# A change to a kernel

A Trainium2 kernel in raw Bass. Each change is traced through the code before it is run; then its result is given, and at the end why.

## The inputs

From the reference program:

~~~python
D_MODEL = 1024
BATCH = 1
SEQ = 256
DEPTH = 1
MEM_LEN = 256
N_BRANCH = 3
MIX_W = D_MODEL // 2
CONV_K = 3
SB_HEADS = 8
SB_HEAD_DIM = MIX_W // SB_HEADS
SB_BLOCK = 128
RET_HEADS = 4
RET_HEAD_DIM = MIX_W // RET_HEADS
RET_CHUNK = 128
XA_HEADS = 4
XA_HEAD_DIM = D_MODEL // XA_HEADS
D_FF = 4 * D_MODEL
ROPE_BASE = 10000.0
EPS = 1e-6
SPLIT_POINTS = tuple(MIX_W * i for i in range(1, 11))
IN_COLS = 10 * MIX_W + N_BRANCH * D_MODEL
DEPTH_2 = 2
N_A_LAYERS = DEPTH_2 // 2
N_B_LAYERS = DEPTH_2 - N_A_LAYERS
DN_ALPHA = (2 * DEPTH_2) ** 0.25
DN_BETA = (8 * DEPTH_2) ** -0.25
SSD_EXPAND = 2
SSD_D_INNER = SSD_EXPAND * D_MODEL
SSD_HEAD_DIM = 64
SSD_N_HEADS = SSD_D_INNER // SSD_HEAD_DIM
SSD_N_GROUPS = 8
SSD_HEADS_PER_GROUP = SSD_N_HEADS // SSD_N_GROUPS
SSD_D_STATE = 128
SSD_CONV = 4
SSD_CHUNK = 128
SSD_GN = SSD_N_GROUPS * SSD_D_STATE
SSD_CONV_DIM = SSD_D_INNER + 2 * SSD_GN
SSD_IN_DIM = 2 * SSD_D_INNER + 2 * SSD_GN + SSD_N_HEADS
SSD_DT_MIN = 0.001
def setup_inputs(seed=0):
    out = dict(first_inputs(seed))
    for name, value in second_inputs(seed + 1).items():
        if name != "x":
            out[name + "_2"] = value
    return out
def setup_inputs(seed=0):
    import zlib
    import numpy as np
    out = dict(_drawn_inputs(seed))
    spreads = {}
    factors = {'b_gate': 8.0,
     'conv_b': 5.17,
     'ret_norm_g': 8.0,
     'norm_xa_g': 8.0,
     'norm_mem_g': 8.0,
     'norm_mlp_g': 3.18,
     'ssd_conv_b_2': 5.761,
     'ssd_D_2': 3.034,
     'ssd_norm_g_2': 7.69,
     'kv_norm_g_2': 8.0,
     'q_norm_g_2': 8.0,
     'ffn_conv_b_2': 6.644}
    for name, (base, spread) in spreads.items():
        noise = np.random.default_rng([zlib.crc32(name.encode()), seed]).standard_normal(out[name].shape)
        drawn = base * np.exp(spread * noise) if base else spread * noise
        out[name] = __import__('jax').numpy.asarray(drawn.astype(out[name].dtype))
    for name, factor in factors.items():
        out[name] = (out[name] * factor).astype(out[name].dtype)
    return out
~~~

## The kernel

This version passes the check below. Parts that the changes do not touch are left out, as marked.

~~~python
import math
from contextlib import ExitStack
import concourse.bass as bass
import numpy as np
from concourse import mybir
F32 = mybir.dt.float32
F32R = mybir.dt.float32r
I32 = mybir.dt.int32
ALU = mybir.AluOpType
ACT = mybir.ActivationFunctionType
AX_X = mybir.AxisListType.X
P = 128
T = 256
NT = T // P
D = 1024
KD = D // P
MIX = D // 2
SB_HEADS, SB_DIM = 8, 64
RET_HEADS, RET_DIM = 4, 128
XA_HEADS, XA_DIM = 4, 256
D_FF = 4 * D
INNER = 2 * D
SSD_HEADS, SSD_P, SSD_GROUPS = 32, 64, 8
XBC = INNER + 2 * SSD_GROUPS * P
MLA_HEADS, NOPE, ROPE = 8, 128, 64
# ... lines 26 to 30 left out
TRI = 3 * P
SLOTS = 5
# ... lines 33 to 36 left out
SSD_UNITS, SSD_PER_UNIT = 16, 4
SSD_RING = 6
LEAD, LEAD_K = 2 * 256 + SSD_HEADS, (3, 3, 2)
BC_ORDER = (6, 7, 0, 1, 2, 3, 4, 5)
def ssd_steps():
    steps = [("none", 0)] * SSD_PER_UNIT
# ... lines 43 to 59 left out
    last = groups - 1
# ... lines 61 to 63 left out
C_IDENT, C_TRI, C_BIG, C_MASK, C_INVF, C_END = 0, 128, 256, 384, 768, 800
# ... lines 65 to 91 left out
class Plan:
    def __init__(self):
        self.units, self.at = [], {}
        self.drains, self.fills = [0] * 8, [0] * 8
        self.use = {}
# ... lines 97 to 99 left out
        self.at[key] = len(self.units)
        self.units.append((w.rearrange("(k p) n -> p k n", p=P)[:, k0:k0 + kt, c0:c0 + n], kt, n))
    def gemm(self, key, unit, bank=None):
# ... lines 103 to 105 left out
        self.use[key] = (bank, self.drains[bank], ("unit", self.at[unit]))
# ... lines 107 to 109 left out
        self.use[key] = (bank, self.drains[bank], ("fill", self.fills[bank]))
# ... lines 111 to 113 left out
        bank, self.turn = self.turn, (self.turn + 1) % 4
# ... lines 115 to 117 left out
        self.use[key] = (bank, self.drains[bank], (signal, value))
        self.drains[bank] += 1
    def sums(self, name, last, banks):
# ... lines 121 to 148 left out
def plan(w):
# ... lines 150 to 153 left out
    SQ, SK, SV, RET, CB, CC, CH, GATE = (MIX * j for j in (3, 4, 5, 6, 0, 1, 2, 10))
# ... lines 155 to 379 left out
def build(nc, w, out):
    plan_ = plan(w)
    use, at, units = plan_.use, plan_.at, plan_.units
    ctx = ExitStack()
    with ctx:
        def sb(name, shape, dt=F32):
            return ctx.enter_context(nc.sbuf_tensor(name, shape, dt))
        def sem(name):
            return ctx.enter_context(nc.semaphore(name))
# ... lines 389 to 392 left out
        h_both = sb("h_both", [P, 2, KD, T], F32R)
        h_hi, h_lo = h_both[:, 0], h_both[:, 1]
        r_hi, r_lo = sb("r_hi", [P, KD, T], F32R), sb("r_lo", [P, KD, T], F32R)
        cst = sb("cst", [P, C_END])
        pv = sb("pv", [P, 5 * P])
        row_dt, row_alog, row_d = sb("row_dt", [P, SSD_HEADS]), sb("row_alog", [P, SSD_HEADS]), sb("row_d", [P, SSD_HEADS])
        row_kv, row_q = sb("row_kv", [P, KV_RANK]), sb("row_q", [P, Q_RANK])
        rows = sb("rows", [P, 2, D])
        xn = sb("xn", [P, NT, D])
        bn = sb("bn", [P, 8, 2, 6])
        mv = sb("mv", [P, 8, 2])
        msq, ms, rstd, mhalf = (sb(n, [P, 8]) for n in ("msq", "ms", "rstd", "mhalf"))
        inv_ms = sb("inv_ms", [P, NT])
        nmx, rsum, rinv = (sb(n, [P, 2, 2]) for n in ("nmx", "rsum", "rinv"))
        ang, turns = sb("ang", [P, NT, 32]), sb("turns", [P, NT, 32])
        pos_i, pos_f = sb("pos_i", [P, NT], I32), sb("pos_f", [P, NT])
        cosm, sinm = sb("cosm", [P, NT, 32]), sb("sinm", [P, NT, 32])
# ... lines 410 to 418 stand in the diff
            n = int(np.prod(shape))
            assert off + n <= ARENA, (off, n)
            v = arena[:, off:off + n]
            if len(shape) == 2:
                v = v.rearrange("p (a b) -> p a b", a=shape[0])
            return v
        ident, tri, mask3, invf = cst[:, C_IDENT:C_TRI], cst[:, C_TRI:C_BIG], cst[:, C_MASK:C_INVF], cst[:, C_INVF:C_END]
        big2 = cst[:, C_BIG:C_MASK].unsqueeze(1).to_broadcast([P, 2, P])
# ... lines 427 to 449 left out
        xs = room(8320, NT, D)
# ... lines 451 to 457 left out
        fcv = [[room(5200 + 512 * (2 * b + x), 2, T) for x in range(2)] for b in range(2)]
        bcT, xsN, szN = room(0, 16, T), room(4096, NT, INNER), room(8192, NT, INNER)
        spad = [room(12288 + 520 * b, 2, T + 4) for b in range(2)]
# ... lines 461 to 467 stand in the diff
        qrT, krT, krN = room(9600, 4, T), room(6144, 2, T), room(10880, NT, P)
        mss = [room(11136 + TRI * b, TRI) for b in range(2)]
        mp = [room(11904 + TRI * b, TRI) for b in range(2)]
        mpT = [room(12672 + TRI * b, TRI) for b in range(2)]
        rtmp = room(13440, 4, 256)
        ftN = room(8192, NT, LEAD)
        psum = ctx.enter_context(nc.psum_tensor("psum", [P, 8, 512], F32))
        bank = [psum[:, i, :] for i in range(8)]
        landed = [sem(f"landed{i}") for i in range(SLOTS)]
        hi_split, lo_split = sem("hi_split"), sem("lo_split")
        hi_begun = sem("hi_begun")
        unit_used = sem("unit_used")
        bank_summed = sem("bank_summed")
        filled = [sem(f"filled{i}") for i in range(8)]
        drained = [sem(f"drained{i}") for i in range(8)]
        x_in = [sem(f"x_in{t}") for t in range(NT)]
        ident_in = sem("ident_in")
        cst_in, cst_a_in, pv_in = sem("cst_in"), sem("cst_a_in"), sem("pv_in")
        mem_in, small_in, pos_in = sem("mem_in"), sem("small_in"), sem("pos_in")
        row_in = [sem(f"row_in{s}") for s in range(2)]
        act_step, dve_step = sem("act_step"), sem("dve_step")
        pool_step = sem("pool_step")
        x_hi = sem("x_hi")
        conv_lo, merged_lo, up_lo, f_lo, f_tap = (sem(n) for n in ("conv_lo", "merged_lo", "up_lo", "f_lo", "f_tap"))
        g_mix_in, squared = sem("g_mix_in"), sem("squared")
        x_scaled = [sem(f"x_scaled{t}") for t in range(NT)]
        first_in, first_hi, zeroed = sem("first_in"), sem("first_hi"), sem("zeroed")
        ms_ready, rstd_ready = sem("ms_ready"), sem("rstd_ready")
        normed = sem("normed")
        row_landed = [sem(f"row_landed{i}") for i in range(SSD_RING)]
        rows_stored, row_masked, s_exp = sem("rows_stored"), sem("row_masked"), sem("s_exp")
        sb_ln, sb_l_ready, sb_exp, sb_a_ready, sb_av = (sem(n) for n in ("sb_ln", "sb_l_ready", "sb_exp", "sb_a_ready", "sb_av"))
        q_rot, rg_sig, ret_out, merged_done = (sem(n) for n in ("q_rot", "rg_sig", "ret_out", "merged_done"))
        xa_max, xa_p, up_sq = sem("xa_max"), sem("xa_p"), sem("up_sq")
# ... lines 502 to 507 stand in the diff
        sin_arg, sin_done, stored = (sem(n) for n in ("sin_arg", "sin_done", "stored"))
        block = ctx.enter_context(nc.Block())
        def view(buf, kt, n):
            return buf[:, 0:kt * n].rearrange("p (k n) -> p k n", k=kt)
        def wait_bank(eng, key):
            b, _, (kind, n) = use[key]
            if kind == "unit":
                eng.wait_ge(unit_used, n + 1)
            elif kind == "fill":
                eng.wait_ge(filled[b], n + 1)
            else:
                eng.wait_ge({"sb_av": sb_av, "ssd_y": ssd_y, "m_o": m_o, "bank_summed": bank_summed}[kind], n)
            return bank[b]
        def wait_drained(eng, key):
            b, n, _ = use[key]
            eng.wait_ge(drained[b], n + 1)
        def wait_w(eng, h):
            if h % 4 == 3:
                wait_drained(eng, ("CB", h // 4))
# ... lines 527 to 532 left out
        for u, (src, kt, n) in enumerate(units):
            pieces = 1 if len(src.shape) == 3 else kt
            landings.append(16 * pieces + (landings[u - SLOTS] if u >= SLOTS else 0))
        group_power = []
        @block.sync
        def _(sp):
            x_tiles = w["x"][0].rearrange("(t p) n -> p t n", p=P)
            sp.dma_start(xn[:, 0, :], x_tiles[:, 0, :]).then_inc(x_in[0], 16)
            def decay_row(h):
# ... lines 542 to 553 stand in the diff
            for u, (src, kt, n) in enumerate(units):
                for h in rows_at.get(u, ()):
                    decay_row(h)
                if u == 1:
# ... lines 558 to 563 left out
                if u >= SLOTS:
                    sp.wait_ge(unit_used, u - SLOTS + 1)
                dst = view(raw[u % SLOTS], kt, n)
                if len(src.shape) == 3:
                    sp.dma_start(dst, src).then_inc(landed[u % SLOTS], 16)
                    continue
                for k in range(kt):
                    sp.dma_start(dst[:, k, :].rearrange("p (h c) -> p h c", h=src.shape[2]), src[:, k]).then_inc(landed[u % SLOTS], 16)
# ... lines 572 to 578 left out
        def _(pool):
            def row(slot, vector):
                pool.dma_start(rows[:, slot, :], vector.partition_broadcast(P)).then_inc(row_in[slot], 16)
# ... lines 582 to 629 left out
            after_norm(1)
            row(1, w["final_g"])
            rsqrt_tiles()
            after_norm(2)
            row(0, w["ln_mix_g_2"][0])
            rsqrt_tiles()
            after_norm(3)
            pool.wait_ge(cum_row, 1)
            pool.dma_start(decay_rows[:, :], crow[:, :]).then_inc(rows_stored, 16)
# ... lines 639 to 645 stand in the diff
                    group_power.append(powers[0])
            rsqrt(4)
            group_power.append(powers[0])
            pool.wait_ge(ssd_y, SSD_HEADS)
# ... lines 650 to 666 left out
        def _(act):
            A = nc.scalar.activation
            steps, parts, nxt = [0], [0], [0]
            def mark(ins):
                ins.then_inc(act_step, 1)
                steps[0] += 1
            def chain(ins):
                mark(ins)
                act.wait_ge(act_step, steps[0])
            def split(u):
                _, kt, n = units[u]
                act.wait_ge(landed[u % SLOTS], landings[u])
                A(whi[u % SLOTS][:, 0:kt * n], raw[u % SLOTS][:, 0:kt * n], ACT.Copy).then_inc(hi_split, 1)
# ... lines 680 to 683 left out
            def hi_half(i):
# ... lines 685 to 687 left out
                A(whi[s][:, c], raw[s][:, c], ACT.Copy).then_inc(hi_split if i else hi_begun, 1)
                nxt[0] += i
            def part(dst, src):
                A(dst, src, ACT.Copy).then_inc(x_hi, 1)
# ... lines 692 to 694 left out
            def copy_bank(dst, key, src):
                b = wait_bank(act, key)
                A(dst, src(b), ACT.Copy).then_inc(drained[use[key][0]], 1)
# ... lines 698 to 700 left out
            def scaled_part_bank(dst, key, col):
                b = wait_bank(act, key)
                for ct in range(2):
                    A(dst[:, ct, :], b[:, T * ct:T * ct + T], ACT.Copy, scale=pv[:, col + ct:col + ct + 1]).then_inc(x_hi, 1)
                    parts[0] += 1
            act.dma_start(xn[:, 1, :], w["x"][0].rearrange("(t p) n -> p t n", p=P)[:, 1, :]).then_inc(x_in[1], 16)
            act.dma_start(ident, w["constants"][:, C_IDENT:C_TRI]).then_inc(ident_in, 16)
# ... lines 708 to 711 left out
            A(whi[0][:, 0:UNIT // 2], raw[0][:, 0:UNIT // 2], ACT.Copy).then_inc(first_hi, 1)
            act.wait_ge(rstd_ready, NT)
            for c in range(2):
                A(xs[:, 1, 512 * c:512 * c + 512], xn[:, 1, 512 * c:512 * c + 512], ACT.Copy, scale=rstd[:, 1:2]).then_inc(x_scaled[1], 1)
            act.wait_ge(landed[0], 16)
            A(whi[0][:, UNIT // 2:], raw[0][:, UNIT // 2:], ACT.Copy).then_inc(hi_split, 1)
# ... lines 718 to 723 left out
            for name in ("sq", "sk"):
                for j in range(2):
# ... lines 726 to 728 left out
                    else:
                        b = wait_bank(act, (name, j))
                        A(skT[0][0:64, 2 * j:2 * j + 2, :], pair(b)[0:64], ACT.Copy)
                        A(skT[1][64:P, 2 * j:2 * j + 2, :], pair(b)[64:P], ACT.Copy).then_inc(drained[use[(name, j)][0]], 1)
# ... lines 733 to 743 left out
            for k in range(14):
                if k:
                    hi()
                if k < SB_HEADS:
# ... lines 748 to 751 left out
                    A(t_, t_, ACT.Ln, bias=1.0).then_inc(sb_ln, 1)
                if k == 0:
                    hi()
                if 1 <= k <= SB_HEADS:
                    wait_drained(act, ("bet", k - 1))
                    a = sb_a[(k - 1) % 2]
                    A(a, a, ACT.Exp).then_inc(sb_exp, 1)
# ... lines 759 to 773 left out
            for n in range(3):
                for hf in range(2):
                    for g in range(3):
# ... lines 777 to 781 left out
                        if g < 2:
# ... lines 783 to 788 left out
                            A(sig[g][:, 1, :], b[:, T:2 * T], ACT.Sigmoid, bias=pv[:, col + 1:col + 2])\
                                .then_inc(drained[use[("gate", n, hf, g)][0]], 1)
# ... lines 791 to 817 left out
            for k in range(XA_HEADS + 3):
# ... lines 819 to 823 left out
                if 1 <= k <= XA_HEADS:
                    i = k - 1
                    b = wait_bank(act, ("xs", i))
                    act.wait_ge(xa_max, i + 1)
                    for t in range(NT):
                        e = A(xp[i % 2][:, t, :], b[:, T * t:T * t + T], ACT.Exp, bias=nmx[:, i % 2, t:t + 1],
                              scale=XA_DIM ** -0.5, accum_out=rsum[:, i % 2, t:t + 1])
                    e.then_inc(drained[use[("xs", i)][0]], 1)
# ... lines 832 to 840 left out
            def low_copy(dst, keys):
# ... lines 842 to 844 left out
                A(dst, psum[:, b0:b0 + 2, T:2 * T], ACT.Copy).then_inc(low_out, 1)
            def mlp_group(g):
                if g == MLP_GROUPS - 1:
                    b = wait_bank(act, ("up", g))
                    A(up_r[g % 3], pair(b), ACT.Relu).then_inc(drained[use[("up", g)][0]], 1)
# ... lines 850 to 854 left out
                A(r_hi[:, 2 * (g % 3):2 * (g % 3) + 2, :], up_s[g % 3], ACT.Copy).then_inc(x_hi, 1)
# ... lines 856 to 880 left out
            act.wait_ge(dt_sum, 1)
            chain(A(dtv[:, :, :], dtb[:, :, :], ACT.Abs))
            chain(A(dtv[:, :, :], dtv[:, :, :], ACT.Exp, scale=-1.0))
            A(dtv[:, :, :], dtv[:, :, :], ACT.Ln, bias=1.0).then_inc(dt_log, 1)
            act.wait_ge(small_in, 96)
            A(expa[:, :], row_alog[:, :], ACT.Exp).then_inc(dt_log, 1)
# ... lines 887 to 892 left out
            def xs_copy(j):
                copy_bank(xsN[:, :, 256 * j:256 * j + 256], ("xsN", j), pair)
            for m in range(16):
# ... lines 896 to 904 left out
                for ct in range(2):
                    A(scv[m % 2][:, ct, :], b[:, T * ct:T * ct + T], ACT.Identity, scale=pv[:, 96 + tile + ct:97 + tile + ct],
                      bias=pv[:, 520 + tile + ct:521 + tile + ct])
                A(spad[m % 2][:, :, 3:3 + T], pair(b), ACT.Copy).then_inc(drained[use[key][0]], 1)
                if m >= 10:
                    xs_copy(m - 10)
# ... lines 911 to 916 stand in the diff
                    for g in range(2):
                        y = yN[q % 2][:, t, 256 * g:256 * g + 256]
                        A(y, y, ACT.Copy, scale=rstd[:, 2 * t + g:2 * t + g + 1]).then_inc(y_done, 1)
# ... lines 920 to 927 stand in the diff
                        if u in (2, 4, 6, 8):
                            for t in range(NT):
                                key, c = ("zz", u // 2 - 1, t), MIX * (u // 2 - 1)
                                b = wait_bank(act, key)
                                A(szN[:, t, c:c + MIX], b[:, :], ACT.Tanh, scale=0.5).then_inc(z_tanh, 1)
                        if u < SSD_UNITS - 1:
                            hi_half(0)
                    if (u, n) == (0, 3):
                        decay(0)
# ... lines 937 to 942 stand in the diff
                            group_norm(h // 8 - 1)
                    if what == "scale":
                        for i in range(2):
# ... lines 946 to 954 left out
            def ffn_first(layer, g, x):
# ... lines 956 to 971 left out
                if direct:
                    A(fpad[p_][x][:, :, 2:2 + T], pair(b), ACT.Copy).then_inc(drained[use[("fu", layer, g, x)][0]], 1)
# ... lines 974 to 978 left out
            def ffn_part(layer, g):
                act.wait_ge(f_prod, 11 * layer + g + 1)
                A(r_hi[:, 2 * (g % 4):2 * (g % 4) + 2, :], fcv[g % 2][0], ACT.Copy).then_inc(x_hi, 1)
# ... lines 982 to 1052 left out
            A(krT[64:P, 1, :], b[64:P, 0:T], ACT.Copy).then_inc(drained[use[("latk", 1)][0]], 1)
# ... lines 1054 to 1082 left out
        def _(dve):
            V = nc.vector
            steps, parts, nxt, powers = [0], [0], [0], [0]
            lows = [0]
            def mark(ins):
                ins.then_inc(dve_step, 1)
                steps[0] += 1
            def chain(ins):
                mark(ins)
                dve.wait_ge(dve_step, steps[0])
# ... lines 1093 to 1102 left out
            def lo_piece(i):
# ... lines 1104 to 1106 left out
                ins = V.tensor_tensor(wlo[s][:, c], raw[s][:, c], whi[s][:, c].bitcast(F32), ALU.subtract)
# ... lines 1108 to 1110 left out
            def lo_half(i):
                if nxt[0] < n_units:
# ... lines 1113 to 1115 left out
                    else:
                        dve.wait_ge(hi_begun, nxt[0] - at[("zz", 0, 0)] - 1)
                    s, c = nxt[0] % SLOTS, slice(kt * n // 2 * i, kt * n // 2 * (i + 1))
                    ins = V.tensor_tensor(wlo[s][:, c], raw[s][:, c], whi[s][:, c].bitcast(F32), ALU.subtract)
# ... lines 1120 to 1135 left out
            def scaled_part_bank(lo_, hi_, key, tile, col):
# ... lines 1137 to 1139 left out
                for ct in range(2):
                    ins = V.scalar_tensor_tensor(lo_[:, tile + ct, :], b[:, T * ct:T * ct + T], pv[:, col + ct:col + ct + 1],
# ... lines 1142 to 1146 left out
            def done(key):
                return drained[use[key][0]]
# ... lines 1149 to 1206 left out
            def layer_norm(name, uses, alpha=ALPHA, lo_name=None, rms=False, piece=None):
# ... lines 1208 to 1215 left out
                def finish(t, after=None):
# ... lines 1217 to 1220 left out
                    def weigh(c):
                        key = name(c, t)
                        x_, b = xn[:, t, halves[c]], bank[use[key][0]][:, :]
                        if rms:
                            ins = V.tensor_tensor(x_, b, rows[:, 1, halves[c]], ALU.mult)
                        else:
                            ins = V.scalar_tensor_tensor(x_, b, mv[:, t, 0:1], rows[:, 0, halves[c]], ALU.subtract, ALU.mult)
                        ins.then_inc(done(key), 1)
                    def scale(c):
# ... lines 1230 to 1281 left out
            for i, half_rounded in enumerate((first_hi, hi_split)):
                dve.wait_ge(half_rounded, 1)
                c = slice(UNIT // 2 * i, UNIT // 2 * (i + 1))
                ins = V.tensor_tensor(wlo[0][:, c], raw[0][:, c], whi[0][:, c].bitcast(F32), ALU.subtract)
# ... lines 1286 to 1316 left out
            for k in range(14):
# ... lines 1318 to 1358 left out
                if k in (10, 11):
                    x_ = rN[k - 10]
                    for t in range(NT):
# ... lines 1362 to 1373 left out
                        dve.wait_ge(dve_step, steps[0])
                        V.tensor_tensor(x_[:, t, :], ropet[:, 0, :], ropet[:, 1, :], ALU.add).then_inc(q_rot, 1)
                if k in (12, 13):
                    j = k - 12
                    b = wait_bank(dve, ("cb", j))
                    V.tensor_tensor(ccT[j], ccT[j], pair(b), ALU.mult).then_inc(done(("cb", j)), 1)
                    part(r_lo[:, 2 * j:2 * j + 2, :], ccT[j], r_hi[:, 2 * j:2 * j + 2, :]).then_inc(conv_lo, 1)
            step = 0
            for n in range(3):
                for hf in range(2):
                    for g in range(3):
                        lo()
                        head = step - 2
                        if 0 <= head < RET_HEADS:
                            b = wait_bank(dve, ("rs", head))
                            V.tensor_tensor(rsT[head % 2], b[:, 0:TRI], ca[:, A_D3 + TRI * head:A_D3 + TRI * (head + 1)], ALU.mult)\
                                .then_inc(done(("rs", head)), 1)
                        if step == 6:
# ... lines 1392 to 1395 left out
                            dve.wait_ge(dve_step, steps[0])
# ... lines 1397 to 1399 left out
                        if step == 7:
                            wait_inverse(ret_inverse)
                            for t in range(NT):
# ... lines 1403 to 1406 left out
                                ins.then_inc(done(("ro", t)), 1)
# ... lines 1408 to 1414 left out
                        if step == 9:
                            dve.wait_ge(dve_step, steps[0])
# ... lines 1417 to 1421 left out
                        if g == 2:
                            for j in range(2):
# ... lines 1424 to 1430 left out
                                V.tensor_tensor(m if n == 0 else scaled[j], pair(b), sig[j], ALU.mult).then_inc(done(key), 1)
# ... lines 1432 to 1460 left out
            for k in range(XA_HEADS + 3):
# ... lines 1462 to 1464 left out
                if 1 <= k <= XA_HEADS:
                    i = k - 1
                    b = wait_bank(dve, ("xs", i))
# ... lines 1468 to 1471 left out
                    wait_drained(dve, ("xs", i))
# ... lines 1473 to 1480 left out
            def xa_sum(c, tiles):
                for t in tiles:
                    key, x_ = ("wxo", c, t), xn[:, t, halves[c]]
                    b = wait_bank(dve, key)
                    V.tensor_tensor(x_, x_, b[:, :], ALU.add).then_inc(done(key), 1)
# ... lines 1486 to 1500 left out
            def mean_squares():
                xa_stats(1)
                dve.wait_ge(dve_step, steps[0])
                for t in range(NT):
                    mark(V.bn_aggr(mv[:, t, :], bn[:, t, 0:2, :]))
                dve.wait_ge(dve_step, steps[0])
# ... lines 1507 to 1534 left out
            for b in range(2):
                mark(V.memset(spad[b][:, :, 0:3], 0.0))
            dve.wait_ge(dve_step, steps[0])
            for t in range(NT):
                wait_drained(dve, ("ft4", 1, t))
            V.tensor_tensor(dtb[:, :, :], ftN[:, :, 512:LEAD], row_dt[:, :].unsqueeze(1).to_broadcast([P, NT, SSD_HEADS]), ALU.add)\
                .then_inc(dt_sum, 1)
            lo()
            for m in range(16):
                if 2 <= m < 15:
                    lo()
                key = ("bc", BC_ORDER[m]) if m < 8 else ("xc", m - 8)
                tile = 16 + 2 * BC_ORDER[m] if m < 8 else 2 * (m - 8)
# ... lines 1548 to 1563 stand in the diff
                        y = scv[m % 2][:, ct, :]
                        ins = V.scalar_tensor_tensor(y, spad[m % 2][:, ct, tap:tap + T], pv[:, 32 * tap + tile + ct:32 * tap + tile + ct + 1],
                                                     y, ALU.mult, ALU.add)
                        if tap:
                            mark(ins)
                    if tap:
# ... lines 1570 to 1575 stand in the diff
                        V.scalar_tensor_tensor(dta[:, t, :], dtv[:, t, :], -1.0, expa[:, :], ALU.mult, ALU.mult).then_inc(dta_ready, 1)
            def prepare(q):
                hs, cols = slice(8 * q, 8 * q + 8), slice(MIX * q, MIX * q + MIX)
                for j in range(2):
                    wait_drained(dve, ("xsN", 2 * q + j))
                    if q >= 2:
                        wait_drained(dve, ("yT", 2 * (q - 2) + j))
                for t in range(NT):
                    x3 = xsN[:, t, cols].rearrange("p (h d) -> p h d", d=SSD_P)
                    y3 = yN[q % 2][:, t, :].rearrange("p (h d) -> p h d", d=SSD_P)
                    mark(V.tensor_tensor(y3, x3, row_d[:, hs].unsqueeze(2).to_broadcast([P, 8, SSD_P]), ALU.mult))
                dve.wait_ge(dve_step, steps[0])
# ... lines 1588 to 1593 stand in the diff
                V.tensor_tensor(y, y, pair(b), ALU.add).then_inc(done(("y", g)), 1)
            def gate(q):
                for g in range(2):
                    wait_drained(dve, ("y", 2 * q + g))
                for t in range(NT):
                    y = yN[q % 2][:, t, :]
                    wait_drained(dve, ("zz", q, t))
                    mark(V.tensor_tensor(y, y, szN[:, t, MIX * q:MIX * q + MIX], ALU.mult))
            def gate_half(q, g):
                wait_drained(dve, ("y", 2 * q + g))
                for t in range(NT):
                    wait_drained(dve, ("zz", q, t))
                y = yN[q % 2][:, :, 256 * g:256 * g + 256]
                mark(V.tensor_tensor(y, y, szN[:, :, MIX * q + 256 * g:MIX * q + 256 * g + 256], ALU.mult))
            def group_stats(q):
                dve.wait_ge(dve_step, steps[0])
                groups = [(2 * t + g, yN[q % 2][:, t, 256 * g:256 * g + 256]) for t in range(NT) for g in range(2)]
                for i, y in groups:
                    mark(V.bn_stats(bn[:, i, 0, :], y))
                dve.wait_ge(dve_step, steps[0])
                for i, y in groups:
                    mark(V.bn_aggr(mv[:, i, :], bn[:, i, 0:1, :]))
# ... lines 1616 to 1621 stand in the diff
                    if what == "tail":
                        lo_half(1)
                    if n == 3 and u < last_norm:
                        lo_half(0)
                    if n == 1 and 0 < u < last_norm:
                        lo_half(1)
                    if n == 2 and u in (2, 4, 6, 8):
                        for t in range(NT):
                            key, c = ("zz", u // 2 - 1, t), MIX * (u // 2 - 1)
                            dve.wait_ge(z_tanh, u - 2 + t + 1)
                            s = szN[:, t, c:c + MIX]
                            V.scalar_tensor_tensor(s, s, 1.0, bank[use[key][0]][:, :], ALU.add, ALU.mult).then_inc(done(key), 1)
                    q = h // 8
                    if what == "head":
                        if h > 8 and h % 8 == 2:
                            add_sums(2 * q - 1)
                            gate(q - 1)
                        if h > 8 and h % 8 == 3:
# ... lines 1640 to 1651 stand in the diff
                        add_sums(7)
                        gate_half(3, 1)
                        wait_inverse(group_stats(3))
                        for i in range(4):
# ... lines 1656 to 1660 left out
            def ffn_taps(layer, g, x):
# ... lines 1662 to 1666 left out
                for tap in (1, 0):
                    for ct in range(2):
# ... lines 1669 to 1671 left out
                        ins = V.scalar_tensor_tensor(y, fpad[g % 2][x][:, ct, tap:tap + T], pv[:, wcol:wcol + 1], y, ALU.mult, ALU.add)
# ... lines 1673 to 1698 left out
            def ffn_pads():
                for b in range(2):
                    for x in range(2):
                        V.memset(fpad[b][x][:, :, 0:2], 0.0).then_inc(dve_step, 1)
                        steps[0] += 1
                dve.wait_ge(dve_step, steps[0])
# ... lines 1705 to 1721 left out
            part(r_lo[:, 2, :], bank[use[("latq", 1)][0]][:, 0:T], r_hi[:, 2, :]).then_inc(done(("latq", 1)), 1)
# ... lines 1723 to 1729 left out
            def rotate(dst1, dst2, x1, x2, cos, sin, tmps):
                for o, a, b in zip(tmps, (x1, x2, x2, x1), (cos, sin, cos, sin)):
                    mark(V.tensor_tensor(o, a, b, ALU.mult))
                dve.wait_ge(dve_step, steps[0])
# ... lines 1734 to 1739 left out
            dve.wait_ge(dve_step, steps[0])
# ... lines 1741 to 1753 left out
            scale = (NOPE + ROPE) ** -0.5
            blocks = (slice(0, P), slice(P, TRI))
            def attend(k):
                if k < MLA_HEADS:
                    b = wait_bank(dve, ("ms", k))
                    V.scalar_tensor_tensor(mss[k % 2], b[:, 0:TRI], scale, mask3, ALU.mult, ALU.add).then_inc(done(("ms", k)), 1)
# ... lines 1760 to 1801 left out
        def _(pe):
            M = nc.tensor.matmul
            halves_normed = [0]
            def claim(key):
                b, n, _ = use[key]
                if n:
                    pe.wait_ge(drained[b], n)
                return bank[b]
# ... lines 1810 to 2111 left out
            def cross(k):
                if k < XA_HEADS:
                    b_unit(at[("xq", k)], r_hi, r_lo, one(("xq", k)), ready=None if k else xT_ready("h2"))
                if 1 <= k <= XA_HEADS:
# ... lines 2116 to 2122 left out
                    last.then_inc(fill(("xs", i)), 1)
# ... lines 2124 to 2286 left out
                half(1, 1, 1)
                return lambda: back(1)
            second_block = ssd_lead()
            for m, j in enumerate(BC_ORDER):
# ... lines 2291 to 2307 stand in the diff
                b = claim(("xsN", j))
                for t in range(NT):
                    for ct in range(2):
                        last = nc.tensor.transpose(b[:, T * t + P * ct:T * t + P * ct + P], sxT[j % 2][:, ct, P * t:P * t + P], ident)
                last.then_inc(fill(("xsN", j)), 1)
            for j in range(8):
# ... lines 2314 to 2341 stand in the diff
                if what == "yT":
                    q, j = h // 2, h % 2
                    pe.wait_ge(y_done, 4 * q + 4)
                    b = claim(("yT", h))
                    for ct in range(2):
                        for t in range(NT):
                            c = P * (2 * j + ct)
                            last = nc.tensor.transpose(b[:, T * ct + P * t:T * ct + P * t + P], yN[q % 2][:, t, c:c + P], ident)
# ... lines 2350 to 2352 left out
            for u in range(SSD_UNITS):
                c, k = u // 2, u % 2
                if c < 4:
                    if k == 0:
                        banks = [claim(("zz", c, t)) for t in range(NT)]
                    a_unit(at[("zz", c, k)], h_hi, h_lo, 4 * k, banks, k == 0, k == 1, between=lambda n: ssd_step(SSD_PER_UNIT * u + n))
# ... lines 2359 to 2465 left out
            def attend(k):
                if k < MLA_HEADS:
# ... lines 2468 to 2475 left out
                    M(b[:, P:TRI], qrT[:, k // 2, P:T], krT[:, k % 2, :], start=False, stop=True).then_inc(fill(("ms", k)), 1)
# ... lines 2477 to 2483 left out
                if k >= 3:
# ... lines 2485 to 2493 left out
                    M(o[:, P:T], vmN[:, 1, cs], mpT[i % 2][:, T:TRI], start=False, stop=True).then_inc(m_o, 1)
# ... lines 2495 to 2556 left out
~~~

## The check

Each version is built for the chip and then run in the instruction-level simulator with its race detector on. The run must end, and the outputs must be finite and agree with the reference within bounds. A version can fail by a data race, a semaphore race, a deadlock, NaN or inf, wrong values, a read of memory that it has not written, or a refusal by the build. The simulator fills memory that was never written with NaN and refuses most reads of bytes that still belong to an earlier tile. The race detector takes semaphore waits and drains, with what follows from them, as order. Queue order serves between TensorE's matmuls and transposes, except in the row-tile case below; on another engine it does not order a compute instruction's write after an earlier compute instruction's read, whatever the distance. It also counts as data races, when nothing orders them, two engines on one PSUM bank and 32-partition quadrant, reads included; two matmuls from different row tiles of one tiling mode into one bank and quadrant; and two Pool instructions in which different Q7 cores both read or both write the same 16 partitions, the cores being counted from each operand's start partition. A wait on an engine's compute instruction covers its earlier compute instructions. Most reads of SBUF or PSUM bytes last written under another tensor's name are refused, padding included.

## Change 1, to the kernel above

~~~diff
--- before.py
+++ after.py
@@ -410,9 +410,9 @@
         dtv, dta, dtb = (sb(n, [P, NT, SSD_HEADS]) for n in ("dtv", "dta", "dtb"))
         negcum = sb("negcum", [P, NT, 2, SSD_HEADS])
         expa = sb("expa", [P, SSD_HEADS])
-        crow = sb("crow", [SSD_HEADS, TRI])
+        crow = sb("crow", [SSD_HEADS, T])
         dec0 = sb("dec0", [P, TRI])
-        decay_rows = nc.dram_tensor("decay_rows", (SSD_HEADS, TRI), F32, kind="Internal").ap()
+        decay_rows = nc.dram_tensor("decay_rows", (SSD_HEADS, T), F32, kind="Internal").ap()
         ARENA = 15500
         arena = sb("arena", [P, ARENA])
         def room(off, *shape):
@@ -461,7 +461,11 @@
         scv = [room(13340 + 512 * b, 2, T) for b in range(2)]
         sxT = [room(14364 + 512 * b, 2, T) for b in range(2)]
         yN = [room(12288 + 1024 * b, NT, MIX) for b in range(2)]
-        dec = [dec0[:, :]] + [rows[:, 1, TRI * b:TRI * b + TRI] for b in range(2)] + [room(14336 + TRI * b, TRI) for b in range(3)]
+        dec = [rows[:, 1, T * b:T * b + T] for b in range(4)] + [room(14336 + T * b, T) for b in range(2)]
+        after = dec0[:, 0:P]
+        x_end = [dec0[:, 0:T], room(14848, T)]
+        cbT = [room(15104 + P * b, P) for b in range(2)]
+        to_end, since = negcum[:, 0, 1, :], negcum[:, 1, 1, :]
         knT, vmN, qnT = room(0, 8, T), room(2048, NT, D), room(4096, 8, T)
         cqN, ckvN = room(6144, NT, Q_RANK), room(6912, NT, KV_RANK + ROPE)
         qrN, qrot = room(7552, NT, MIX), room(8576, NT, MIX)
@@ -502,6 +506,8 @@
         f_conv, f_silu, f_prod, f_last = (sem(n) for n in ("f_conv", "f_silu", "f_prod", "f_last"))
         low_out = sem("low_out")
         dt_sum, dt_log, dta_ready, cum_row = sem("dt_sum"), sem("dt_log"), sem("dta_ready"), sem("cum_row")
+        factors_ready, cb_copied, x_end_ready, off_done, off_scaled = (
+            sem(n) for n in ("factors_ready", "cb_copied", "x_end_ready", "off_done", "off_scaled"))
         s_conv, s_silu, xdt_ready, s_w, ssd_y, y_done = (sem(n) for n in ("s_conv", "s_silu", "xdt_ready", "s_w", "ssd_y", "y_done"))
         z_tanh, sk_zeroed = sem("z_tanh"), sem("sk_zeroed")
         lat_ready, q_roped, m_max, m_exp, m_p, m_o = (sem(n) for n in ("lat_ready", "q_roped", "m_max", "m_exp", "m_p", "m_o"))
@@ -542,12 +548,12 @@
                 if h == 0:
                     sp.wait_ge(rows_stored, 16)
                     sp.wait_ge(normed, 12)
-                elif h == 3:
+                elif h == 4:
                     wait_bank(sp, ("xsN", 7))
                 elif h >= SSD_RING:
                     sp.wait_ge(ssd_y, h - SSD_RING + 1)
                 sp.dma_start(dec[h % SSD_RING], decay_rows[h, :].partition_broadcast(P)).then_inc(row_landed[h % SSD_RING], 16)
-            rows_at = {at[("zz", 0, 0)] + SLOTS - 1: [0, 1, 2], at[("zz", 0, 1)] + SLOTS: [3, 4, 5]}
+            rows_at = {at[("zz", 0, 0)] + SLOTS - 1: [0, 1, 2, 3], at[("zz", 0, 1)] + SLOTS: [4, 5]}
             for n, (what, h) in enumerate(SSD_STEPS):
                 if what == "head" and 2 <= h < SSD_HEADS - SSD_RING + 2:
                     rows_at.setdefault(at[("zz", 0, 0)] + SLOTS + n // SSD_PER_UNIT, []).append(h + SSD_RING - 2)
@@ -639,7 +645,7 @@
             for h in range(SSD_HEADS):
                 pool.wait_ge(row_landed[h % SSD_RING], 16 * (h // SSD_RING + 1))
                 d = dec[h % SSD_RING]
-                diagonal = d.rearrange("p (a t) -> p a t", a=3)[:, 0:3:2, :]
+                diagonal = d.rearrange("p (a t) -> p a t", a=2)
                 nc.gpsimd.tensor_tensor(diagonal, diagonal, big2, ALU.add).then_inc(row_masked, 1)
                 if h > 8 and h % 8 == 4:
                     rsqrt(4)
@@ -911,6 +917,14 @@
             ssd_silu(15)
             xs_copy(6)
             nc.scalar.preload_act_table_set("exp_and_others")
+            wait_drained(act, "cum")
+            A(to_end, to_end, ACT.Exp).then_inc(factors_ready, 1)
+            A(since, negcum[:, 1, 0, :], ACT.Exp, scale=-1.0).then_inc(factors_ready, 1)
+            def copy_scores(g):
+                b = wait_bank(act, ("CB", g))
+                if g >= 2:
+                    act.wait_ge(off_done, g - 1)
+                A(cbT[g % 2], b[:, P:T], ACT.Copy).then_inc(cb_copied, 1)
             def group_norm(q):
                 act.wait_ge(rstd_ready, group_power[q])
                 for t in range(NT):
@@ -920,8 +934,8 @@
             def decay(h):
                 act.wait_ge(row_masked, h + 1)
                 d = dec[h % SSD_RING]
-                A(d[:, 0:T], d[:, 0:T], ACT.Exp, bias=negcum[:, 0, 0, h:h + 1])
-                A(d[:, T:TRI], d[:, T:TRI], ACT.Exp, bias=negcum[:, 1, 0, h:h + 1]).then_inc(s_exp, 1)
+                A(d[:, 0:P], d[:, 0:P], ACT.Exp, bias=negcum[:, 0, 0, h:h + 1])
+                A(d[:, P:T], d[:, P:T], ACT.Exp, bias=negcum[:, 1, 0, h:h + 1]).then_inc(s_exp, 1)
             for u in range(SSD_UNITS):
                 for n, (what, h) in enumerate(SSD_STEPS[SSD_PER_UNIT * u:SSD_PER_UNIT * (u + 1)]):
                     if n == 1:
@@ -937,6 +951,8 @@
                     if n == 3 and u < SSD_UNITS - 1:
                         hi_half(1)
                     if what == "head":
+                        if h % 4 == 0:
+                            copy_scores(h // 4)
                         if h > 0:
                             decay(h)
                         if h > 8 and h % 8 == 4:
@@ -1548,16 +1564,11 @@
                 if m == 5:
                     b = wait_bank(dve, "cum")
                     sums = b[:, 0:2 * SSD_HEADS].rearrange("p (t h) -> p t h", t=NT)
-                    V.tensor_scalar(negcum[:, :, :, :], sums.unsqueeze(2).to_broadcast([P, NT, 2, SSD_HEADS]), -1.0, None, ALU.mult)\
-                        .then_inc(done("cum"), 1)
+                    V.tensor_copy(to_end, b[:, 2 * SSD_HEADS:3 * SSD_HEADS])
+                    V.tensor_scalar(negcum[:, :, 0, :], sums, -1.0, None, ALU.mult).then_inc(done("cum"), 1)
                 if m == 7:
                     b = wait_bank(dve, "cumT")
-                    H = SSD_HEADS
-                    mark(V.tensor_scalar(crow[:, 0:P], b[0:H, 0:P], -1.0, None, ALU.mult))
-                    V.tensor_scalar(crow[:, 2 * P:TRI], b[0:H, P:2 * P], -1.0, None, ALU.mult).then_inc(done("cumT"), 1)
-                    dve.wait_ge(dve_step, steps[0])
-                    wait_drained(dve, "cumT")
-                    V.tensor_scalar(crow[:, P:2 * P], crow[:, 2 * P:TRI], crow[:, P - 1:P], None, ALU.add).then_inc(cum_row, 1)
+                    V.tensor_scalar(crow[:, :], b[0:SSD_HEADS, 0:T], -1.0, None, ALU.mult).then_inc(cum_row, 1)
                 wait_drained(dve, key)
                 for tap in (2, 1, 0):
                     for ct in range(2):
@@ -1570,6 +1581,7 @@
                         dve.wait_ge(dve_step, steps[0])
                 ins.then_inc(s_conv, 1)
                 if m == 0:
+                    V.tensor_scalar(after, tri, -1.0, 1.0, ALU.mult, ALU.add).then_inc(dta_ready, 1)
                     dve.wait_ge(dt_log, 2)
                     chain(V.scalar_tensor_tensor(dtv[:, :, :], dtb[:, :, :], 0.0, dtv[:, :, :], ALU.max, ALU.add))
                     for t in range(NT):
@@ -1588,6 +1600,21 @@
                 for t in range(NT):
                     x3 = xsN[:, t, cols].rearrange("p (h d) -> p h d", d=SSD_P)
                     V.tensor_tensor(x3, x3, dtv[:, t, hs].unsqueeze(2).to_broadcast([P, 8, SSD_P]), ALU.mult).then_inc(xdt_ready, 1)
+            def scale_to_end(g):
+                dve.wait_ge(xdt_ready, 2 * (g // 2) + 2)
+                dve.wait_ge(factors_ready, 2)
+                if g == 1:
+                    wait_bank(dve, ("xsN", 7))
+                if g >= 2:
+                    dve.wait_ge(off_done, g - 1)
+                heads = slice(4 * g, 4 * g + 4)
+                V.tensor_tensor(x_end[g % 2].rearrange("p (h d) -> p h d", d=SSD_P),
+                                xsN[:, 0, 256 * g:256 * g + 256].rearrange("p (h d) -> p h d", d=SSD_P),
+                                to_end[:, heads].unsqueeze(2).to_broadcast([P, 4, SSD_P]), ALU.mult).then_inc(x_end_ready, 1)
+            def scale_off(g):
+                dve.wait_ge(off_done, g + 1)
+                y = bank[use[("y", g)][0]][:, T:2 * T].rearrange("p (h d) -> p h d", d=SSD_P)
+                V.tensor_tensor(y, y, since[:, 4 * g:4 * g + 4].unsqueeze(2).to_broadcast([P, 4, SSD_P]), ALU.mult).then_inc(off_scaled, 1)
             def add_sums(g):
                 y = yN[g // 2 % 2][:, :, 256 * (g % 2):256 * (g % 2) + 256]
                 b = wait_bank(dve, ("y", g))
@@ -1616,6 +1643,7 @@
                 return inverse(4, 4 * LN_EPS, True)
             dve.wait_ge(s_conv, 16)
             prepare(0)
+            scale_to_end(0)
             last_norm = [what for what, _ in SSD_STEPS].index("tail") // SSD_PER_UNIT
             for u in range(SSD_UNITS):
                 for n, (what, h) in enumerate(SSD_STEPS[SSD_PER_UNIT * u:SSD_PER_UNIT * (u + 1)]):
@@ -1640,12 +1668,17 @@
                             group_stats(q - 1)
                         dve.wait_ge(s_exp, h + 1)
                         b = wait_bank(dve, ("CB", h // 4))
-                        V.tensor_tensor(dec[h % SSD_RING], dec[h % SSD_RING], b[:, 0:TRI], ALU.mult)\
+                        d = dec[h % SSD_RING].rearrange("p (a t) -> p a t", a=2)
+                        V.tensor_tensor(d, d, b[:, 0:2 * T].rearrange("p (a t) -> p a t", a=2)[:, :, 0:P], ALU.mult)\
                             .then_inc(done(("CB", h // 4)) if h % 4 == 3 else s_w, 1)
+                        if h % 4 == 1:
+                            scale_off(h // 4)
                         if h % 8 == 6:
                             add_sums(2 * q)
                         if h % 8 == 7 and q < 3:
                             prepare(q + 1)
+                        if h % 4 == 3 and h < SSD_HEADS - 1:
+                            scale_to_end(h // 4 + 1)
                         if h == SSD_HEADS - 1:
                             gate_half(3, 0)
                     if what == "tail":
@@ -2291,17 +2324,18 @@
                 if m >= 2:
                     b_unit(at[("bc", j)], h_hi, h_lo, one(("bc", j)), ready=(lambda k: second_block() if k == 3 else None) if m == 2 else None)
                 if m == 4:
-                    pe.wait_ge(dta_ready, 2)
+                    pe.wait_ge(dta_ready, 3)
                     pe.wait_ge(cst_in, 16)
                     b = claim("cum")
                     for t in range(NT):
-                        last = M(b[:, SSD_HEADS * t:SSD_HEADS * (t + 1)], tri, dta[:, t, :], start=True, stop=True)
+                        M(b[:, SSD_HEADS * t:SSD_HEADS * (t + 1)], tri, dta[:, t, :], start=True, stop=True)
+                    last = M(b[:, 2 * SSD_HEADS:3 * SSD_HEADS], after, dta[:, 0, :], start=True, stop=True)
                     last.then_inc(fill("cum"), 1)
                 if m == 7:
                     wait_drained(pe, "cum")
                     b = claim("cumT")
                     for t in range(NT):
-                        last = nc.tensor.transpose(b[0:2 * SSD_HEADS, P * t:P * t + P], negcum[:, t, :, :].rearrange("p a h -> p (a h)"), ident)
+                        last = nc.tensor.transpose(b[0:SSD_HEADS, P * t:P * t + P], negcum[:, t, 0, :], ident)
                     last.then_inc(fill("cumT"), 1)
             def xs_transpose(j):
                 pe.wait_ge(s_silu, 9 + j)
@@ -2314,28 +2348,35 @@
                 b_unit(at[("xc", j)], h_hi, h_lo, one(("xc", j)),
                        between=(lambda c: xs_transpose(j - 2) if c == 1 else None) if j >= 2 else None)
             xs_transpose(6)
-            y_bank, so_banks = [], []
+            y_bank, y_next, so_banks = [], [], []
             def ssd_scores(g):
                 b = claim(("CB", g))
                 M(b[:, 0:T], bcT[:, g, 0:P], bcT[:, 8 + g, :], start=True, stop=True)
                 M(b[:, T:TRI], bcT[:, g, P:T], bcT[:, 8 + g, P:T], start=True, stop=True).then_inc(fill(("CB", g)), 1)
+            def ssd_off(g):
+                pe.wait_ge(cb_copied, g + 1)
+                pe.wait_ge(x_end_ready, g + 1)
+                y_next[:] = [claim(("y", g))]
+                M(y_next[0][:, T:2 * T], cbT[g % 2], x_end[g % 2], start=True, stop=True).then_inc(off_done, 1)
             def ssd_y_of(h):
                 wait_w(pe, h)
                 xs = slice(SSD_P * h, SSD_P * h + SSD_P)
                 if h % 8 == 0:
                     pe.wait_ge(xdt_ready, 2 * (h // 8) + 2)
                 if h % 4 == 0:
-                    y_bank[:] = [claim(("y", h // 4))]
+                    y_bank[:] = y_next
+                    pe.wait_ge(off_scaled, h // 4 + 1)
                 y_0, y_1 = [y_bank[0][:, T * t + SSD_P * (h % 4):T * t + SSD_P * (h % 4) + SSD_P] for t in range(NT)]
                 s = dec[h % SSD_RING]
                 M(y_0, s[:, 0:P], xsN[:, 0, xs], start=True, stop=True)
-                M(y_1, s[:, P:T], xsN[:, 0, xs], start=True, stop=False)
-                M(y_1, s[:, T:TRI], xsN[:, 1, xs], start=False, stop=True).then_inc(ssd_y, 1)
+                M(y_1, s[:, P:T], xsN[:, 1, xs], start=False, stop=True, skip_group_check=True).then_inc(ssd_y, 1)
             def ssd_step(n):
                 what, h = SSD_STEPS[n]
                 if what == "head":
                     if h >= 2:
                         ssd_y_of(h - 2)
+                    if h % 4 == 0:
+                        ssd_off(h // 4)
                 if what == "tail":
                     ssd_y_of(SSD_HEADS - 2)
                     ssd_y_of(SSD_HEADS - 1)
~~~

### Trace

1. Hunks in order.
 - `crow` and `decay_rows` shrink from TRI=384 to T=256 columns.
 - `dec` becomes four T-wide slots in `rows[:, 1]` and two at arena 14336 and 14592. New views: `after` and `x_end[0]` in `dec0`, `x_end[1]` at 14848, `cbT` at 15104 and 15232, and `to_end`/`since` in `negcum[:, t, 1, :]`.
 - Five new semaphores.
 - SP: the `h == 3` wait moves to `h == 4`; `rows_at` lists become [0..3] and [4, 5].
 - Pool: `diagonal` is the whole slot, viewed a=2.
 - ACT: two exponentials with `factors_ready`, `copy_scores(g)`, narrower `decay`, and a call at heads with h % 4 == 0.
 - DVE: the evacuations of "cum" and "cumT", `after`, `scale_to_end`, `scale_off`, and a strided CB product.
 - PE: a third "cum" matmul, narrower "cumT" transposes, `ssd_off`, and `y_1` reduced to one `start=False` matmul.

2. Sizes. The four row slots fill 4·256 = 1024 = D columns. The arena slots run 14336..14848, `x_end[1]` to 15104, `cbT` to 15360, under 15500. `crow[:, :]` is 256 wide, as is `decay_rows`. Bounds hold.

3. Overlay with `sxT`. `sxT[0]` is 14364..14876 and `sxT[1]` is 14876..15388, so slots 4 and 5, `x_end[1]` and `cbT` lie over them. SP waits `("xsN", 7)` at h == 4, and `scale_to_end(1)` waits the same key. `copy_scores(0)` waits only for the fill of ("CB", 0); whether that matmul follows `xs_transpose(7)` stands in lines left out. Not decided here.

4. `dec0`. `after` is written at m == 0 with `dta_ready`; PE waits `dta_ready` 3, which covers that write and both `dta` tiles. `scale_to_end(0)` overwrites `dec0` after `factors_ready` 2, which follows ACT's `wait_drained(act, "cum")`, itself after the fill of "cum". Write-after-read is ordered through PE, DVE, ACT and DVE.

5. "cum" evacuation. DVE copies columns 64..96 to `to_end`, then `tensor_scalar` increments `done("cum")`. One drain as before, and the wait on it covers the earlier copy. `since` reads `negcum[:, 1, 0, :]` with scale -1, hence exp(cum). Both arrive written before use.

6. "cumT" evacuation. The removed lines held `V.tensor_scalar(crow[:, 2 * P:TRI], ...).then_inc(done("cumT"), 1)` and `wait_drained(dve, "cumT")`. The new line is `V.tensor_scalar(crow[:, :], b[0:SSD_HEADS, 0:T], -1.0, None, ALU.mult).then_inc(cum_row, 1)`. Is the drain of "cumT" still signalled anywhere? No printed line increments `drained[use["cumT"][0]]` for this key now. The removed increment also had to satisfy the removed wait on exactly n + 1, so it was the one drain of the key.

7. Consequence for the bank. The plan records each use with `(bank, self.drains[bank], ...)`, counting earlier drains in that bank; no hunk touches `Plan`. Let cumT have n drains before it. The next key in that bank carries n + 1, and `claim` does `if n: pe.wait_ge(drained[b], n)`. The semaphore stands at n, because cumT contributed nothing. The next increment would come from evacuating that next key, whose matmul is behind this very wait on PE. PE can therefore never pass it.

8. Is the bank used again? The bank number of "cumT" stands in left-out lines. After m == 7 come eight "xc" units, eight "xsN" groups, "zz" (two banks at once), "CB", "y", "yT", and the FFN and attention layers over eight banks. Turn-chosen banks cycle `(self.turn + 1) % 4`, so a bank among 0..3 is met within a few units; a bank of 4..7 would be reused by the SSD sums or later layers. Reuse is close to certain, and most choices meet it before head 0.

9. CB bank readers. `copy_scores(g)` reads CB on ACT and the product of head 4g reads it on DVE. For g ≥ 1, `copy_scores(g)` precedes `decay(4g)`, whose `s_exp` DVE awaits, so the reads are ordered. For g = 0, `decay(0)` runs at `(u, n) == (0, 3)`, and the first four steps begin as "none", so `copy_scores(0)` comes after it. DVE then waits `s_exp` ≥ 1 and the CB fill, neither of which covers the copy. The Trainium skill's page on PSUM says two engines in one bank and quadrant collide even when both read. A second fault: a bank race at head 0, if the run gets there.

10. Accumulation into `y_1`. `ssd_off` writes columns 256..511 with start=True, and `scale_off` rescales them. Then `M(y_0, ..., start=True, stop=True)` writes in the same 2 KiB bank, and `y_1` follows with start=False. The same page says a first matmul clears the written bits of the whole bank for the quadrants it touches. Those of `y_1` are thus clear and `y_1` overwrites: the carried state is dropped from tile 1. A third fault, seen only in final values.

11. The y bank claim. `ssd_off(g)` at head 4g claims while group g-1 is unfinished until head 4g+1. With two banks, y(g-2) has been drained: by `add_sums(2q)` at h % 8 == 6, or `add_sums(2q - 1)` at h % 8 == 2. The bank assignment is left out, so only that reading is checked.

12. Slot reuse. `x_end[g % 2]` and `cbT[g % 2]` for g ≥ 2 wait `off_done` g-1, meaning matmul g-2 is done. Rows h ≥ 6 still wait `ssd_y` h-5. Both counts fit.

13. Weighing. Three faults stand: the lost drain of "cumT", the unordered CB reads at head 0, and the overwritten `y_1`. The lost drain blocks PE at the next claim of that bank, on every schedule, probably during the "xc"/"xsN" stretch or the SSD start. The CB race needs head 0 to be reached; the values need the run to end. The forecast is a hang, with the bank race next if the cumT bank happens to be reclaimed only after head 0.

Verdict before the run: it deadlocks (chance of passing: 2 in 100).

### Result

The version deadlocked.

~~~text
DeadlockException: Deadlock detected!
simulate(): machine quiescent with 64 timeline(s) still parked — deadlock:
  core 0 I-1394: parked on SemWait { wait: SyncWait { sync_type: semaphore, id: 108, ant_name: Some("unit_used"), wait_mode: sem_ge_imm, wait_value: Some(103), wait_reg: None }, receive_overhead_ns: 4 }
  core 0 I-266: parked on SemWait { wait: SyncWait { sync_type: semaphore, id: 108, ant_name: Some("unit_used"), wait_mode: sem_ge_imm, wait_value: Some(103), wait_reg: None }, receive_overhead_ns: 0 }
  core 0 I-3510: parked on SemWait { wait: SyncWait { sync_type: semaphore, id: 121, ant_name: Some("drained3"), wait_mode: sem_ge_imm, wait_value: Some(28), wait_reg: None }, receive_overhead_ns: 7 }
[cut]
~~~

## Trying a fix

Steps 6 and 7: the hang fits the lost "cumT" drain; SP's `unit_used` 103 is then starvation. The message is cut. Restore that drain and let Pool wait on it; also mend steps 9 and 10.

~~~diff
--- before.py
+++ after.py
@@ -641,5 +641,5 @@
             rsqrt_tiles()
             after_norm(3)
-            pool.wait_ge(cum_row, 1)
+            wait_drained(pool, "cumT")
             pool.dma_start(decay_rows[:, :], crow[:, :]).then_inc(rows_stored, 16)
             for h in range(SSD_HEADS):
@@ -1569,5 +1569,5 @@
                 if m == 7:
                     b = wait_bank(dve, "cumT")
-                    V.tensor_scalar(crow[:, :], b[0:SSD_HEADS, 0:T], -1.0, None, ALU.mult).then_inc(cum_row, 1)
+                    V.tensor_scalar(crow[:, :], b[0:SSD_HEADS, 0:T], -1.0, None, ALU.mult).then_inc(done("cumT"), 1)
                 wait_drained(dve, key)
                 for tap in (2, 1, 0):
@@ -1669,4 +1669,5 @@
                         dve.wait_ge(s_exp, h + 1)
                         b = wait_bank(dve, ("CB", h // 4))
+                        dve.wait_ge(cb_copied, h // 4 + 1)
                         d = dec[h % SSD_RING].rearrange("p (a t) -> p a t", a=2)
                         V.tensor_tensor(d, d, b[:, 0:2 * T].rearrange("p (a t) -> p a t", a=2)[:, :, 0:P], ALU.mult)\
@@ -2369,5 +2370,5 @@
                 y_0, y_1 = [y_bank[0][:, T * t + SSD_P * (h % 4):T * t + SSD_P * (h % 4) + SSD_P] for t in range(NT)]
                 s = dec[h % SSD_RING]
-                M(y_0, s[:, 0:P], xsN[:, 0, xs], start=True, stop=True)
+                M(y_0, s[:, 0:P], xsN[:, 0, xs], start=False, stop=True, skip_group_check=True)
                 M(y_1, s[:, P:T], xsN[:, 1, xs], start=False, stop=True, skip_group_check=True).then_inc(ssd_y, 1)
             def ssd_step(n):
~~~

One increment now frees the "cumT" bank and tells Pool that `crow` is written. DVE waits `cb_copied` before its CB read. `ssd_off` clears the bank's bits and sets only columns 256 to 511, so `y_0` overwrites with `start=False` and `y_1` adds to the scaled state. The risks are the left-out places of `ssd_scores` and `xs_transpose(7)`, the y bank assignment, and a fault hidden until now. A pass is the likelier outcome. Chance of passing: 77 in 100.

The patched version passed the check.

The pass confirms that the four hunks together clear the check; the patched version was not run on a chip. It cures the fault and gives up no part of the change. No run tested the `cb_copied` wait or `y_0`'s `start=False` alone. The wait repeats at all four heads of a group, though by step 9 only head 0 needs it. The declaration of `cum_row` is left unused. The bank of "cumT" stands in left-out lines.

## Why change 1 failed

The rule is that the drains the plan counts for a bank must equal the drains the program signals; it comes from `Plan` and `claim`, in the code. Before the change, `done("cumT")` on the second evacuation kept the two equal. For `y_1`, the Trainium skill's page on PSUM gives the rule of step 10, and before the change each head opened its own `y_1` group with `start=True`, so cleared bits did no harm. A chip would hang too: the debugging page of the Trainium skill names unsatisfiable semaphore waits as a usual cause of hangs.

The trace in hindsight. Steps 6 and 7 decided it, and they hold. Step 8 rested on the left-out bank number ("Reuse is close to certain"); the hang, gone once the drain is back, bears out that a later use came, not which key. Step 3 left `copy_scores(0)` against `sxT` open on left-out lines, and step 11 left the y banks open; the patched version changes neither and passes, so neither is a fault the check finds. The run of change 1 reported neither the second nor the third fault, steps 9 and 10. The patched version has neither: DVE waits `cb_copied` before its product, and `y_0` has `start=False`, so the written bits that `ssd_off` set stay set.

To carry over. When a change rewrites the instruction that evacuates a PSUM bank, check that the new code still raises the drain that the plan counts for that key, once and not before the last read of the bank, since later claims of the bank wait on the running total.
